# A change to a kernel

A Trainium2 kernel in Tile. Each change is traced through the code before it is run; then its result is given, and at the end why.

## The inputs

From the reference program:

~~~python
D_MODEL = 1024
BATCH = 1
SEQ = 1024
DEPTH = 1
D_INNER = 2 * D_MODEL
D_ATTN = D_INNER // 2
D_SSM = D_INNER - D_ATTN
SB_HEAD_DIM = 64
SB_HEADS = D_ATTN // SB_HEAD_DIM
SSM_HEAD_DIM = 64
SSM_HEADS = D_SSM // SSM_HEAD_DIM
SSM_GROUPS = 2
SSM_STATE = 128
CONV_WIDTH = 4
SSD_CHUNK = 128
Q_BLOCK = 128
NORM_EPS = 1e-6
D_XBC = D_SSM + 2 * SSM_GROUPS * SSM_STATE
D_PROJ = 4 * D_ATTN + D_XBC + SSM_HEADS + D_SSM
DT_MIN = 1e-3
DT_MAX = 1e-1
kernel_name = "hybrid_stickbreak_ssd_layer"
_drawn_inputs = setup_inputs
def setup_inputs(seed: int = 0) -> dict:
    key = jax.random.key(seed)
    ks = jax.random.split(key, 16)
    f = jnp.float32
    nrm = jax.random.normal
    x = nrm(ks[0], (BATCH, SEQ, D_MODEL), f)
    c = nrm(ks[1], (BATCH, D_MODEL), f)
    w_ada = nrm(ks[2], (DEPTH, D_MODEL, 3 * D_MODEL), f) * D_MODEL ** -0.5
    b_ada = 0.02 * nrm(ks[3], (DEPTH, 3 * D_MODEL), f)
    norm_in_gain = 1.0 + 0.1 * nrm(ks[4], (DEPTH, D_MODEL), f)
    w_in = nrm(ks[5], (DEPTH, D_MODEL, D_PROJ), f) * D_MODEL ** -0.5
    conv_w = nrm(ks[6], (DEPTH, CONV_WIDTH, D_XBC), f) * CONV_WIDTH ** -0.5
    conv_b = 0.02 * nrm(ks[7], (DEPTH, D_XBC), f)
    dt0 = jnp.exp(jax.random.uniform(ks[8], (DEPTH, SSM_HEADS), f, math.log(DT_MIN), math.log(DT_MAX)))
    dt_bias = dt0 + jnp.log(-jnp.expm1(-dt0))
    a_log = jnp.log(jax.random.uniform(ks[9], (DEPTH, SSM_HEADS), f, 1.0, 16.0))
    d_skip = 1.0 + 0.1 * nrm(ks[10], (DEPTH, SSM_HEADS), f)
    sb_norm_gain = 1.0 + 0.1 * nrm(ks[11], (DEPTH, D_ATTN), f)
    ssm_norm_gain = 1.0 + 0.1 * nrm(ks[12], (DEPTH, D_SSM), f)
    w_out = nrm(ks[13], (DEPTH, D_INNER, D_MODEL), f) * D_INNER ** -0.5
    norm_f_gain = 1.0 + 0.1 * nrm(ks[14], (D_MODEL,), f)
    return {"x": x, "c": c, "w_ada": w_ada, "b_ada": b_ada, "norm_in_gain": norm_in_gain,
            "w_in": w_in, "conv_w": conv_w, "conv_b": conv_b, "dt_bias": dt_bias,
            "a_log": a_log, "d_skip": d_skip, "sb_norm_gain": sb_norm_gain,
            "ssm_norm_gain": ssm_norm_gain, "w_out": w_out, "norm_f_gain": norm_f_gain}
def setup_inputs(seed=0):
    import zlib
    import numpy as np
    out = dict(_drawn_inputs(seed))
    spreads = {}
    factors = {'conv_b': 7.982, 'd_skip': 4.35}
    for name, (base, spread) in spreads.items():
        noise = np.random.default_rng([zlib.crc32(name.encode()), seed]).standard_normal(out[name].shape)
        drawn = base * np.exp(spread * noise) if base else spread * noise
        out[name] = jnp.asarray(drawn.astype(out[name].dtype))
    for name, factor in factors.items():
        out[name] = (out[name] * factor).astype(out[name].dtype)
    return out
~~~

## The kernel

This version passes the check below.

~~~python
from contextlib import ExitStack
import concourse.bass as bass
import concourse.tile as tile
from concourse import mybir
from concourse.masks import make_identity
from concourse._compat import with_exitstack
F32 = mybir.dt.float32
F32R = mybir.dt.float32r
AF = mybir.ActivationFunctionType
ALU = mybir.AluOpType
AX = mybir.AxisListType
P = 128
S = 1024
D = 1024
KT = 8
TB = 8
HALF = 512
DP = 6672
EPS = 1e-6
C_Q, C_K, C_V, C_Z, C_XBC, C_DT, C_ZS = 0, 1024, 2048, 3072, 4096, 5632, 5648
@with_exitstack
def hybrid_layer_kernel(
    ctx: ExitStack,
    tc: tile.TileContext,
    x: bass.AP,
    c: bass.AP,
    w_ada: bass.AP,
    b_ada: bass.AP,
    norm_in_gain: bass.AP,
    w_in: bass.AP,
    conv_w: bass.AP,
    conv_b: bass.AP,
    dt_bias: bass.AP,
    a_log: bass.AP,
    d_skip: bass.AP,
    sb_norm_gain: bass.AP,
    ssm_norm_gain: bass.AP,
    w_out: bass.AP,
    norm_f_gain: bass.AP,
    out: bass.AP,
):
    nc = tc.nc
    V, A, G, T, SP = nc.vector, nc.scalar, nc.gpsimd, nc.tensor, nc.sync
    pinned = [False]
    def K(ins):
        return tc.keep_in_program_order(ins) if pinned[0] else ins
    cp = ctx.enter_context(tc.tile_pool(name="cp", bufs=1))
    hp = ctx.enter_context(tc.tile_pool(name="hp", bufs=1))
    wp = ctx.enter_context(tc.tile_pool(name="wp", bufs=2))
    sp = ctx.enter_context(tc.tile_pool(name="sp", bufs=2))
    dr = ctx.enter_context(tc.tile_pool(name="dr", bufs=1, space=bass.MemoryType.DRAM))
    pj = ctx.enter_context(tc.tile_pool(name="pj", bufs=2, space=bass.MemoryType.PSUM))
    pz = ctx.enter_context(tc.tile_pool(name="pz", bufs=3, space=bass.MemoryType.PSUM))
    pt = ctx.enter_context(tc.tile_pool(name="pt", bufs=2, space=bass.MemoryType.PSUM))
    pv = ctx.enter_context(tc.tile_pool(name="pv", bufs=1, space=bass.MemoryType.PSUM))
    uid = [0]
    def mk(pool, tag, shape, dtype=F32, bufs=None):
        uid[0] += 1
        kw = {} if bufs is None else {"bufs": bufs}
        return pool.tile(shape, dtype, tag=tag, name=f"{tag}_{uid[0]}", **kw)
    def const(name, shape, dtype=F32):
        return cp.tile(shape, dtype, tag=name, name=name)
    def big(dtype=F32):
        return mk(sp, "big", [P, S], dtype, bufs=8)
    def duo(dtype=F32):
        return mk(sp, "be", [P, 2, S], dtype, bufs=4)
    def bank(pool, tag):
        return mk(pool, tag, [P, HALF])
    rows = mk(sp, "cbm", [P, 2, P], bufs=2)[:, 0, :]
    SP.dma_start(rows[0:8, :], c.rearrange("o (k p) -> (o k) p", p=P))
    SP.dma_start(rows[8:24, :], b_ada[:, 0:2048].rearrange("o (k p) -> (o k) p", p=P))
    SP.dma_start(rows[24:32, :], norm_in_gain.rearrange("o (k p) -> (o k) p", p=P))
    ident = const("ident", [P, P])
    make_identity(nc, ident)
    ones = const("ones", [P, P])
    G.memset(ones, 1.0)
    eps_t = const("eps_t", [P, 2])
    G.memset(eps_t[:, 0:1], EPS)
    G.memset(eps_t[:, 1:2], 4.0 * EPS)
    pr = bank(pv, "pv")
    K(T.transpose(pr[:, :32], rows[0:32, :], ident[0:32, 0:32]))
    cols = const("cols", [P, P])
    V.tensor_copy(cols[:, 0:32], pr[:, :32])
    cact = const("cact", [P, 8])
    A.activation(cact, cols[:, 0:8], AF.Tanh, scale=0.5)
    V.scalar_tensor_tensor(cact, cact, 1.0, cols[:, 0:8], op0=ALU.add, op1=ALU.mult)
    V.tensor_scalar_mul(cact, cact, 0.5)
    def late_consts():
        tri = const("tri", [P, P])
        G.affine_select(out=tri, in_=ones, compare_op=ALU.is_ge, fill=0.0, base=0,
                        pattern=[[1, P]], channel_multiplier=-1)
        tmp4 = mk(sp, "st", [P, 4, P], bufs=2)
        trigt = tmp4[:, 0, :]
        G.affine_select(out=trigt, in_=ones, compare_op=ALU.is_gt, fill=0.0, base=0,
                        pattern=[[-1, P]], channel_multiplier=1)
        rowb = tmp4[:, 1, :]
        G.dma_start(rowb[0:48, :], conv_w.rearrange("o t (k p) -> (o t k) p", p=P))
        G.dma_start(rowb[48:60, :], conv_b.rearrange("o (k p) -> (o k) p", p=P))
        G.dma_start(rowb[60:68, :], sb_norm_gain.rearrange("o (k p) -> (o k) p", p=P))
        G.dma_start(rowb[68:76, :], ssm_norm_gain.rearrange("o (k p) -> (o k) p", p=P))
        dsk = const("dsk", [8, 2])
        G.dma_start(dsk, d_skip.rearrange("o (k e) -> (o k) e", e=2))
        dtb = const("dtb", [P, 16])
        G.dma_start(dtb, dt_bias.broadcast_to([P, 16]))
        alog = const("alog", [P, 16])
        V.tensor_copy(alog[:, 0:1], gsc[:, KT - 1:KT])
        G.dma_start(alog, a_log.broadcast_to([P, 16]))
        dsk_rows = tmp4[0:8, 2, :]
        V.tensor_copy(dsk_rows.rearrange("k (e r) -> k e r", e=2),
                      dsk.unsqueeze(2).broadcast_to([8, 2, 64]))
        pr = bank(pv, "pv")
        K(T.transpose(pr[:, :76], rowb[0:76, :], ident[0:76, 0:76]))
        V.tensor_copy(cols[:, 32:108], pr[:, :76])
        pr = bank(pv, "pv")
        K(T.transpose(pr[:, :8], dsk_rows, ident[0:8, 0:8]))
        dcol = const("dcol", [P, 8])
        V.tensor_copy(dcol, pr[:, :8])
        cw = const("cw", [P, 60])
        V.tensor_scalar_mul(cw, cols[:, 32:92], 0.5)
        aneg = const("aneg", [P, 16])
        A.activation(aneg, alog, AF.Exp)
        V.tensor_scalar_mul(aneg, aneg, -1.0)
        return tri, trigt, tmp4[:, 3, :], dtb, dcol, cw, aneg
    def run(gen):
        for _ in gen:
            pass
    def chain(*gens):
        for g_ in gens:
            yield from g_
    def weave(*parts, until_first=False):
        live = [[g_, tot, 0.0] for g_, tot in parts]
        head = live[0]
        while live if not until_first else head in live:
            it = min(live, key=lambda z: z[2] / z[1])
            try:
                it[2] += next(it[0])
            except StopIteration:
                live.remove(it)
    h_hi, h_lo = [None] * KT, [None] * KT
    def wtile(dtype, tag):
        return mk(wp, tag, [P, 544], dtype, bufs={"raw": 2, "whi": 4, "wlo": 4}[tag])
    def split(raw, n, lo_eng=None):
        hi, lo = wtile(F32R, "whi")[:, :n], wtile(F32R, "wlo")[:, :n]
        if pinned[0]:
            V.tensor_copy(hi, raw[:, :n])
        else:
            A.copy(hi, raw[:, :n])
        (lo_eng or G).tensor_tensor(lo, raw[:, :n], hi.bitcast(F32), op=ALU.subtract)
        return hi, lo
    last_w = [None]
    def load_f(col, tag="raw"):
        halves = []
        for g in range(2):
            raw = wtile(F32, tag)[:, :HALF]
            last_w[0] = SP.dma_start(raw.rearrange("p (k f) -> p k f", f=P),
                                     w_in[0][g * HALF:(g + 1) * HALF, col:col + P]
                                     .rearrange("(k p) f -> p k f", p=P))
            halves.append(raw)
        return halves
    def split_f(halves):
        return [split(raw, HALF) for raw in halves]
    def mm_f(ps, wts, k, b):
        ws = slice(k % 4 * P, (k % 4 + 1) * P)
        whi, wlo = wts[k // 4]
        for n, (w, h) in enumerate(((whi, h_hi[k]), (whi, h_lo[k]), (wlo, h_hi[k]))):
            K(T.matmul(ps, w[:, ws], h[:, b * HALF:(b + 1) * HALF],
                       start=(k == 0 and n == 0), stop=(k == KT - 1 and n == 2)))
    def inproj_f(col, evac):
        wts = split_f(load_f(col))
        for b in range(2):
            ps = bank(pj, "pj")
            for k in range(KT):
                mm_f(ps, wts, k, b)
                yield 0.7
            evac(b, ps)
    def inproj_v(vc, with_dt, v_tiles, dt_raw):
        n = 272 if with_dt else 256
        wts = {}
        for k0 in range(0, KT, 2):
            raw = wtile(F32, "raw")
            rv = raw[:, :2 * n].rearrange("p (k f) -> p k f", f=n)
            rs = slice(k0 * P, (k0 + 2) * P)
            SP.dma_start(rv[:, :, :256], w_in[0][rs, C_V + vc * 256:C_V + (vc + 1) * 256]
                         .rearrange("(k p) f -> p k f", p=P))
            if with_dt:
                SP.dma_start(rv[:, :, 256:272], w_in[0][rs, C_DT:C_DT + 16]
                             .rearrange("(k p) f -> p k f", p=P))
            whi, wlo = split(raw, 2 * n)
            for k in range(2):
                wts[k0 + k] = (whi, wlo, slice(k * n, (k + 1) * n))
        for i in range(TB):
            ps = bank(pj, "pj")
            ts_ = slice(i * P, (i + 1) * P)
            for k in range(KT):
                whi, wlo, ws = wts[k]
                K(T.matmul(ps[:, :n], h_hi[k][:, ts_], whi[:, ws], start=(k == 0), stop=False))
                K(T.matmul(ps[:, :n], h_hi[k][:, ts_], wlo[:, ws], start=False, stop=False))
                K(T.matmul(ps[:, :n], h_lo[k][:, ts_], whi[:, ws], start=False, stop=(k == KT - 1)))
                if k == 3:
                    yield 1.4
            for j in range(2):
                A.copy(v_tiles[j][:, i * P:(i + 1) * P], ps[:, j * P:(j + 1) * P])
            if with_dt:
                V.tensor_tensor(dt_raw[:, i, :], ps[:, 256:272], dtb, op=ALU.add)
            yield 1.4
    def v_alloc():
        return [mk(sp, "v", [P, S], bufs=3) for _ in range(2)]
    xt = [None] * TB
    ssq = const("ssq", [P, TB])
    rstd = const("rstd", [P, TB])
    shc = const("shc", [P, 8])
    gsc = const("gsc", [P, 8])
    ind = const("ind", [P, 1])
    V.tensor_reduce(ind, ident.rearrange("p (q r) -> p q r", r=32)[:, :, 0], axis=AX.X, op=ALU.add)
    cact32 = mk(sp, "st", [P, KT, 32], bufs=2)
    V.tensor_copy(cact32, cact.unsqueeze(2).broadcast_to([P, KT, 32]))
    def load_x(i):
        xt[i] = big()
        SP.dma_start(xt[i], x[0, i * P:(i + 1) * P, :])
    def load_ada(k):
        pair = []
        for s in range(2):
            n = 2 * k + s
            if n == 15:
                aw = duo()[:, 0].rearrange("p (k s f) -> p k s f", s=2, f=P)
            elif n < 8:
                tag = f"h{'hl'[s]}{7 - k}"
                aw = hp.tile([P, 4, 2, P], F32, tag=tag, name=f"aw{n}")
            else:
                tag, bufs = (("bc", 4), ("v", 3), ("bc", 4), ("v", 3), ("bc", 4), ("v", 3),
                             ("bc", 4))[n - 8]
                aw = mk(sp, tag, [P, 4, 2, P], bufs=bufs)
            for e in range(2):
                SP.dma_start(aw[:, :, e, :],
                             w_ada[0][4 * s * P:4 * (s + 1) * P, e * D + k * P:e * D + (k + 1) * P]
                             .rearrange("(k p) f -> p k f", p=P))
            pair.append(aw)
        return pair
    aws = [None] * KT
    first = []
    aws[0] = load_ada(0)
    for i in range(4):
        load_x(i)
    for col, tag in ((10, "raw"), (8, "wlo")):
        first.append(load_f(C_XBC + col * P, tag))
    for k in (1, 2):
        aws[k] = load_ada(k)
    for i in range(4, TB):
        load_x(i)
    for k in range(3, KT):
        aws[k] = load_ada(k)
    def norm_x(i):
        junk = mk(sp, "om", [P, 1028], bufs=2)
        A.activation(junk[:, :S], xt[i], AF.Square, accum_out=ssq[:, i:i + 1])
        A.activation(rstd[:, i:i + 1], ssq[:, i:i + 1], AF.Sqrt, scale=1.0 / D, bias=eps_t[:, 0:1])
        V.reciprocal(rstd[:, i:i + 1], rstd[:, i:i + 1])
        V.tensor_scalar_mul(xt[i], xt[i], rstd[:, i:i + 1])
    def ada_cols(k):
        pa = bank(pv, "pv") if k % 2 == 0 else bank(pz, "pz")
        for kk in range(KT):
            q = kk % 4
            K(T.matmul(pa[32 * q:32 * q + 32, 0:256], cact32[:, kk, :],
                     aws[k][kk // 4][:, q].rearrange("p s f -> p (s f)"),
                     start=(kk < 4), stop=(kk >= 4)))
        rws = mk(sp, "cbm", [P, 2, P], bufs=2)
        V.tensor_copy(rws.rearrange("p s f -> p (s f)"), pa[:, 0:256])
        for s in range(2):
            K(T.matmul(pa[:, 256 + s:257 + s], rws[:, s, :], ind, start=True, stop=True))
        V.tensor_tensor(shc[:, k:k + 1], pa[:, 256:257], cols[:, 8 + k:9 + k], op=ALU.add)
        V.tensor_tensor(gsc[:, k:k + 1], pa[:, 257:258], cols[:, 16 + k:17 + k], op=ALU.add)
        V.tensor_scalar(gsc[:, k:k + 1], gsc[:, k:k + 1], 1.0, cols[:, 24 + k:25 + k],
                        op0=ALU.add, op1=ALU.mult)
    hfs = duo()
    n_mod = [0]
    def modulate(k, hb):
        if hb == 0:
            h_hi[k] = hp.tile([P, S], F32R, tag=f"hh{k}", name=f"hh{k}")
            h_lo[k] = hp.tile([P, S], F32R, tag=f"hl{k}", name=f"hl{k}")
        ptt = bank(pt, "pt")
        for q in range(4):
            i = hb * 4 + q
            K(T.transpose(ptt[:, q * P:(q + 1) * P], xt[i][:, k * P:(k + 1) * P], ident))
        sl = slice(hb * HALF, (hb + 1) * HALF)
        n_mod[0] += 1
        hf = hfs[:, n_mod[0] // 2 % 2, n_mod[0] % 2 * HALF:(n_mod[0] % 2 + 1) * HALF]
        A.activation(hf, ptt, AF.Identity, scale=gsc[:, k:k + 1], bias=shc[:, k:k + 1])
        V.tensor_copy(h_hi[k][:, sl], hf)
        (G if hb else V).tensor_tensor(h_lo[k][:, sl], hf, h_hi[k][:, sl].bitcast(F32), op=ALU.subtract)
    def mm_h(k, hb):
        ws = slice(k * P, (k + 1) * P)
        sl = slice(hb * HALF, (hb + 1) * HALF)
        for n, (w, h) in enumerate(((0, h_hi[k]), (1, h_hi[k]), (0, h_lo[k]))):
            for ps, wt in ((ps_c, first[0]), (ps_b, first[1])):
                K(T.matmul(ps[hb], wt[w][:, ws], h[:, sl],
                         start=(k == 0 and n == 0), stop=(k == KT - 1 and n == 2)))
    WARM = 24
    ps_c = [bank(pj, "pj"), bank(pj, "pj")]
    ps_b = [bank(pz, "pz"), bank(pz, "pz")]
    ada_cols(0)
    for i in range(4):
        norm_x(i)
    wlos = duo(F32R)
    for n in range(2):
        whi, wlo = mk(sp, "sq", [P, S], F32R, bufs=2), wlos[:, n]
        for g, raw in enumerate(first[n]):
            sl = slice(g * HALF, (g + 1) * HALF)
            V.tensor_copy(whi[:, sl], raw)
            (V if n else G).tensor_tensor(wlo[:, sl], raw, whi[:, sl].bitcast(F32), op=ALU.subtract)
        first[n] = (whi, wlo)
    modulate(0, 0)
    for n in range(WARM):
        K(T.matmul(ps_b[1][:, :P], xt[0][:, :P], ones, start=True, stop=True))
    ada_cols(1)
    modulate(1, 0)
    mm_h(0, 0)
    ada_cols(2)
    modulate(2, 0)
    mm_h(1, 0)
    for i in range(4, TB):
        norm_x(i)
    modulate(0, 1)
    ada_cols(3)
    mm_h(2, 0)
    modulate(1, 1)
    mm_h(0, 1)
    modulate(2, 1)
    mm_h(1, 1)
    for k in range(3, KT):
        modulate(k, 0)
        modulate(k, 1)
        if k + 1 < KT:
            ada_cols(k + 1)
        if k == 3:
            mm_h(2, 1)
        else:
            mm_h(k - 1, 0)
            mm_h(k - 1, 1)
    mm_h(KT - 1, 0)
    mm_h(KT - 1, 1)
    tri, trigt, acT, dtb, dcol, cw, aneg = late_consts()
    def conv_in(u, b, ps):
        A.copy(u[:, 3 + b * HALF:3 + (b + 1) * HALF], ps)
    def conv_buf():
        u = mk(sp, "om", [P, 1028], bufs=2)
        G.memset(u[:, 0:3], 0.0)
        return u
    def conv_post(j, u, dst):
        V.tensor_scalar(dst, u[:, 3:3 + S], cw[:, 36 + j:37 + j], cw[:, 48 + j:49 + j],
                        op0=ALU.mult, op1=ALU.add)
        for tap in range(2, -1, -1):
            V.scalar_tensor_tensor(dst, u[:, tap:tap + S], cw[:, 12 * tap + j:12 * tap + j + 1],
                                   dst, op0=ALU.mult, op1=ALU.add)
        th = mk(sp, "th", [P, S], bufs=1)
        A.activation(th, dst, AF.Tanh)
        V.scalar_tensor_tensor(dst, th, 1.0, dst, op0=ALU.add, op1=ALU.mult)
    def conv_tile(j, dst):
        box = []
        def evac(b, ps):
            if b == 0:
                box.append(conv_buf())
            conv_in(box[0], b, ps)
        yield from inproj_f(C_XBC + j * P, evac)
        conv_post(j, box[0], dst)
    u_d = dr.tile([KT, P, S], F32, tag="u_d", name="u_d")
    y_d = dr.tile([KT, P, S], F32, tag="y_d", name="y_d")
    sq_s = mk(sp, "sq", [P, S], bufs=2)
    xs = [None] * 8
    Cg, Bg = [None, None], [None, None]
    Cg[0] = mk(sp, "bc", [P, S], bufs=4)
    Bg[0] = mk(sp, "bc", [P, S], bufs=4)
    for j, ps, dst in ((10, ps_c, Cg[0]), (8, ps_b, Bg[0])):
        u = conv_buf()
        for b in range(2):
            conv_in(u, b, ps[b])
        conv_post(j, u, dst)
    v_cur = v_alloc()
    tmp3 = mk(sp, "st", [P, 4, P], bufs=2)
    dt_raw = tmp3[:, 3, :].rearrange("p (i h) -> p i h", h=16)
    run(inproj_v(0, True, v_cur, dt_raw))
    def xs_tiles(js):
        for j in js:
            xs[j] = big()
            yield from conv_tile(j, xs[j])
    def bc_tiles(g):
        Cg[g] = mk(sp, "bc", [P, S], bufs=4)
        yield from conv_tile(10 + g, Cg[g])
        Bg[g] = mk(sp, "bc", [P, S], bufs=4)
        yield from conv_tile(8 + g, Bg[g])
    dt_f = dt_raw.rearrange("p i h -> p (i h)")
    ex = tmp3[:, 0, :]
    V.scalar_tensor_tensor(ex, dt_f, -1.0, dt_f, op0=ALU.mult, op1=ALU.min)
    A.activation(ex, ex, AF.Exp)
    den = tmp3[:, 1, :]
    V.tensor_scalar_add(den, ex, 2.0)
    V.reciprocal(den, den)
    V.tensor_tensor(ex, ex, den, op=ALU.mult)
    usq = den
    V.tensor_tensor(usq, ex, ex, op=ALU.mult)
    ser = tmp3[:, 2, :]
    NT = 10
    V.tensor_scalar(ser, usq, 1.0 / (2 * NT + 1), 1.0 / (2 * NT - 1), op0=ALU.mult, op1=ALU.add)
    for n in range(NT - 2, -1, -1):
        V.tensor_tensor(ser, ser, usq, op=ALU.mult)
        V.tensor_scalar_add(ser, ser, 1.0 / (2 * n + 1))
    V.tensor_tensor(ser, ser, ex, op=ALU.mult)
    dt_t = const("dt_t", [P, TB, 16])
    dt_tf = dt_t.rearrange("p i h -> p (i h)")
    V.tensor_scalar(dt_tf, dt_f, 0.0, None, op0=ALU.max)
    V.scalar_tensor_tensor(dt_tf, ser, 2.0, dt_tf, op0=ALU.mult, op1=ALU.add)
    ld = tmp3[:, 1, :].rearrange("p (i h) -> p i h", h=16)
    ldf = ld.rearrange("p i h -> p (i h)")
    V.tensor_tensor(ld, dt_t, aneg.unsqueeze(1).broadcast_to([P, TB, 16]), op=ALU.mult)
    pr = bank(pt, "pt")
    K(T.matmul(pr[:, 0:P], tri, ldf, start=True, stop=True))
    K(T.matmul(pr[:, P:2 * P], trigt, ldf, start=True, stop=True))
    K(T.matmul(pr[:, 2 * P:3 * P], ldf, tri, start=True, stop=True))
    acum = const("acum", [P, TB, 16])
    V.tensor_copy(acum.rearrange("p i h -> p (i h)"), pr[:, 0:P])
    dte = const("dte", [P, TB, 16])
    A.activation(dte.rearrange("p i h -> p (i h)"), pr[:, P:2 * P], AF.Exp)
    V.tensor_copy(acT, pr[:, 2 * P:3 * P])
    acT_d = dr.tile([P, P], F32, tag="acT_d", name="acT_d")
    A.dma_start(acT_d, acT)
    run(xs_tiles(range(0, 4)))
    def ssd_group(g):
        Ct, Bt = Cg[g], Bg[g]
        st = None
        hs = slice(8 * g, 8 * g + 8)
        for ch in range(TB):
            ts_ = slice(ch * P, (ch + 1) * P)
            am = duo().rearrange("p u (h t) -> p u h t", t=P)
            abc, m = am[:, 0], am[:, 1]
            r0 = ch * 16 + 8 * g
            A.dma_start(abc, acT_d[r0:r0 + 8, :].unsqueeze(0).broadcast_to([P, 8, P]))
            for h in range(8):
                V.tensor_scalar(m[:, h, :], abc[:, h, :], acum[:, ch, 8 * g + h:8 * g + h + 1], 0.0,
                                op0=ALU.subtract, op1=ALU.min)
            A.activation(m, m, AF.Exp)
            A.activation(abc, abc, AF.Exp)
            cd = mk(sp, "cdy", [P, 8], bufs=2)
            V.tensor_copy(cd, abc[:, :, P - 1])
            pc = bank(pt, "pt")
            K(T.matmul(pc[:, 0:P], Bt[:, ts_], Ct[:, ts_], start=True, stop=True))
            K(T.transpose(pc[:, P:2 * P], Bt[:, ts_], ident))
            cbm = mk(sp, "cbm", [P, 2, P], bufs=2)
            V.tensor_tensor(cbm[:, 0, :], pc[:, 0:P], tri, op=ALU.mult)
            V.tensor_copy(cbm[:, 1, :], pc[:, P:2 * P])
            V.tensor_tensor(m, m, cbm[:, 0:1, :].broadcast_to([P, 8, P]), op=ALU.mult)
            px = bank(pt, "pt")
            for j in range(4):
                K(T.transpose(px[:, j * P:(j + 1) * P], xs[4 * g + j][:, ts_], ident))
            xd = mk(sp, "sq" if ch % 2 else "v", [P, 2, 8, 64], bufs=2 if ch % 2 else 3)
            V.tensor_tensor(xd[:, 0], px.rearrange("p (h r) -> p h r", r=64),
                            dt_t[:, ch, hs].unsqueeze(2).broadcast_to([P, 8, 64]), op=ALU.mult)
            py = bank(pz, "pz")
            if ch > 0:
                G.tensor_tensor(abc, abc, Ct[:, ts_].unsqueeze(1).broadcast_to([P, 8, P]), op=ALU.mult)
            for j in range(4):
                for e in range(2):
                    h = 2 * j + e
                    po = py[64 * e:64 * e + 64, j * P:(j + 1) * P]
                    K(T.matmul(po, xd[:, 0, h, :], m[:, h, :], start=True, stop=(ch == 0)))
                if ch > 0:
                    for e in range(2):
                        h = 2 * j + e
                        po = py[64 * e:64 * e + 64, j * P:(j + 1) * P]
                        K(T.matmul(po, st[:, h, :], abc[:, h, :], start=False, stop=True))
            for j in range(4):
                jj = 4 * g + j
                V.scalar_tensor_tensor(xs[jj][:, ts_], xs[jj][:, ts_], dcol[:, jj:jj + 1],
                                       py[:, j * P:(j + 1) * P], op0=ALU.mult, op1=ALU.add)
            if ch < TB - 1:
                G.tensor_tensor(xd[:, 1], xd[:, 0],
                                dte[:, ch, hs].unsqueeze(2).broadcast_to([P, 8, 64]), op=ALU.mult)
                pst = bank(pv, "pv")
                K(T.matmul(pst, cbm[:, 1, :], xd[:, 1].rearrange("p h r -> p (h r)"), start=True, stop=True))
                nst = mk(sp, "st", [P, 8, 64], bufs=2)
                psv = pst.rearrange("p (h r) -> p h r", r=64)
                if ch == 0:
                    V.tensor_copy(nst, psv)
                else:
                    V.tensor_tensor(nst, st, cd.unsqueeze(2).broadcast_to([P, 8, 64]), op=ALU.mult)
                    V.tensor_tensor(nst, nst, psv, op=ALU.add)
                st = nst
            yield 3.4
    def gate_ssm(j):
        box = []
        def evac(b, ps):
            if b == 0:
                box.append(mk(sp, "th", [P, S], bufs=1))
            th, sl = box[0], slice(b * HALF, (b + 1) * HALF)
            A.activation(th[:, sl], ps, AF.Tanh, scale=0.5)
            V.scalar_tensor_tensor(th[:, sl], th[:, sl], 1.0, ps, op0=ALU.add, op1=ALU.mult)
            V.tensor_tensor(xs[j][:, sl], xs[j][:, sl], th[:, sl], op=ALU.mult)
        yield from inproj_f(C_ZS + j * P, evac)
        if j == 0:
            A.activation(sq_s, xs[j], AF.Square)
        else:
            sq = mk(sp, "om", [P, 1028], bufs=2)
            A.activation(sq[:, :S], xs[j], AF.Square)
            G.tensor_tensor(sq_s, sq_s, sq[:, :S], op=ALU.add)
        G.tensor_tensor(xs[j], xs[j], cols[:, 100 + j:101 + j].broadcast_to([P, S]), op=ALU.mult)
        SP.dma_start(u_d[j], xs[j])
    def row_rstd(sq, eps_i, name):
        pr_ = bank(pt, "pt")
        for i in range(TB):
            K(T.matmul(pr_[:, i:i + 1], sq[:, i * P:(i + 1) * P], ones[:, 0:1], start=True, stop=True))
        r = const(name, [P, TB])
        A.activation(r, pr_[:, 0:TB], AF.Sqrt, scale=1.0 / D, bias=eps_t[:, eps_i:eps_i + 1])
        V.reciprocal(r, r)
        return r
    sq_a_box = []
    def chunks(w):
        if w <= 512:
            return [(0, max(w, 256))]
        if w == 640:
            return [(0, 384), (384, 256)]
        return [(0, 512), (512, w - 512)] if w != 768 else [(0, 512), (512, 256)]
    def qk(p, box):
        parts = []
        def evac(b, ps):
            if b == 0:
                parts.extend((big(F32R), big(F32R)))
            hi, lo = parts[-2:]
            sl = slice(b * HALF, (b + 1) * HALF)
            A.copy(hi[:, sl], ps)
            V.tensor_tensor(lo[:, sl], ps, hi[:, sl].bitcast(F32), op=ALU.subtract)
        for base in (C_Q, C_K):
            yield from inproj_f(base + p * P, evac)
        box[p] = parts
    zgs = {}
    def zgate_evac(p):
        def evac(b, ps):
            if b == 0:
                zgs[p] = mk(sp, "bc", [P, S], bufs=4)
            zg = zgs[p][:, b * HALF:(b + 1) * HALF]
            A.activation(zg, ps, AF.Tanh, scale=0.5)
            V.scalar_tensor_tensor(zg, zg, 1.0, ps, op0=ALU.add, op1=ALU.mult)
            V.tensor_scalar(zg, zg, cols[:, 92 + p:93 + p], 0.5, op0=ALU.mult, op1=ALU.mult)
        return evac
    def zgate(p):
        yield from inproj_f(C_Z + p * P, zgate_evac(p))
    LAG = 2
    BLOCKS = (7, 6, 5, 4, 3, 2, 1, 0)
    def attn_all(box, vs, need):
        tiles, pav = {}, {}
        steps = [(p, i) for p in range(8) for i in BLOCKS]
        def scores(p, i):
            need(p)
            qh, ql, kh, kl = box[p]
            u, W = i % 2, (i + 1) * P
            if u == 1:
                tiles[p, i // 2] = [duo(), duo()]
            tl = tiles[p, i // 2]
            oms = [mk(sp, "om", [P, 1028], bufs=2), mk(sp, "bc", [P, S], bufs=4)]
            for e in range(2):
                G.memset(tl[e][:, u, W - 1:W], 0.0)
            for (c0, cw_) in chunks(W):
                zs = [bank(pz, "pz") for _ in range(2)]
                for n, (a, k_) in enumerate(((qh, kh), (qh, kl), (ql, kh))):
                    for e in range(2):
                        r = slice(64 * e, 64 * e + 64)
                        K(T.matmul(zs[e][:, :cw_], a[r, i * P:(i + 1) * P], k_[r, c0:c0 + cw_],
                                 start=(n == 0), stop=(n == 2)))
                use = min(cw_, W - c0)
                last = c0 + use == W
                for e in range(2):
                    A.activation(oms[e][:, c0:c0 + use], zs[e][:, :use], AF.Sigmoid, scale=-0.125)
                    A.activation(tl[e][:, u, c0:c0 + use - last], zs[e][:, :use - last], AF.Sigmoid, scale=0.125)
                yield p, {512: 2.0, 384: 1.7, 256: 1.3}[cw_]
            for e in range(2):
                be, om = tl[e][:, u], oms[e]
                diag, rest = om[:, W - P:W][:, ::-1], om[:, 0:W - P][:, ::-1]
                V.tensor_tensor_scan(diag, diag, ident[:, ::-1], 0.0, op0=ALU.mult, op1=ALU.max)
                if i:
                    V.tensor_tensor_scan(rest, rest, rest, om[:, W - P:W - P + 1], op0=ALU.mult, op1=ALU.bypass)
                V.tensor_tensor(be[:, :W - 1], be[:, :W - 1], om[:, 1:W], op=ALU.mult)
        def turned(p, i):
            for e in range(2):
                be = tiles[p, i // 2][e][:, i % 2]
                for j0 in range(0, i + 1, 4):
                    j1 = min(i + 1, j0 + 4)
                    ptt = bank(pt, "pt")
                    for j in range(j0, j1):
                        K(T.transpose(ptt[:, (j - j0) * P:(j - j0 + 1) * P], be[:, j * P:(j + 1) * P], ident))
                    A.copy(be[:, j0 * P:j1 * P], ptt[:, :(j1 - j0) * P])
                yield p, 2.0 if e == 1 and i % 2 == 0 else 0.7
        def values(p, i0):
            tl, hb, q0 = tiles.pop((p, i0 // 2)), i0 // 4, i0 % 4
            if q0 == 2:
                pav[p] = bank(pv, "pv")
            for j in range(i0 + 2):
                u = int(j > i0)
                for e in range(2):
                    K(T.matmul(pav[p][64 * e:64 * e + 64, (q0 + u) * P:(q0 + 2) * P],
                             vs[p][:, j * P + 64 * e:j * P + 64 * e + 64],
                             tl[e][:, u:2, j * P:(j + 1) * P], start=(j == 0), stop=(j > i0)))
                if j % 4 == 3:
                    yield p, 0.3
            if q0 == 2:
                return
            sl = slice(hb * HALF, (hb + 1) * HALF)
            if p == 0 and hb == 1:
                sq_a_box.append(mk(sp, "sq", [P, S], bufs=2))
            sq_a = sq_a_box[0]
            if p == 0:
                A.activation(sq_a[:, sl], pav[p], AF.Square)
            else:
                sq = mk(sp, "th", [P, S], bufs=1)
                A.activation(sq[:, sl], pav[p], AF.Square)
                G.tensor_tensor(sq_a[:, sl], sq_a[:, sl], sq[:, sl], op=ALU.add)
            V.tensor_tensor(zgs[p][:, sl], pav[p], zgs[p][:, sl], op=ALU.mult)
            if hb == 0:
                SP.dma_start(y_d[p], zgs[p])
        for g in range(len(steps) + LAG):
            if g < len(steps):
                yield from scores(*steps[g])
            if g >= LAG:
                p, i = steps[g - LAG]
                yield from turned(p, i)
                if i % 2 == 0:
                    yield from values(p, i)
    row = {}
    def gate_sum():
        gate_b = row["sum"] = mk(sp, "sq", [P, S], bufs=2)
        for k in range(KT):
            for g in range(2):
                gw = wtile(F32, "raw")[:, :HALF]
                sl = slice(g * HALF, (g + 1) * HALF)
                SP.dma_start(gw, w_ada[0][k * P:(k + 1) * P, 2048 + g * HALF:2048 + (g + 1) * HALF])
                if k == 0:
                    V.tensor_scalar_mul(gate_b[:, sl], gw, cact[:, 0:1])
                else:
                    V.scalar_tensor_tensor(gate_b[:, sl], gw, cact[:, k:k + 1], gate_b[:, sl],
                                           op0=ALU.mult, op1=ALU.add)
            yield 0.05
    def gate_row():
        gate_b = row["sum"]
        for b in range(2):
            sl = slice(b * HALF, (b + 1) * HALF)
            gw = wtile(F32, "raw")[:, :HALF]
            SP.dma_start(gw[0:1, :], b_ada[:, 2048 + b * HALF:2048 + (b + 1) * HALF])
            V.tensor_tensor(gate_b[0:1, sl], gate_b[0:1, sl], gw[0:1, :], op=ALU.add)
            pg = bank(pj, "pj")
            K(T.matmul(pg, ones, gate_b[:, sl], start=True, stop=True))
            V.tensor_copy(gate_b[:, sl], pg)
        yield 1.7
        row["gate"] = gate_b
    def load_wout(base, hi_t, lo_t, k, tag):
        for g in range(2):
            raw = wtile(F32, tag)[:, :HALF]
            sl = slice(g * HALF, (g + 1) * HALF)
            with tc.issue_after(last_w[0].ins):
                SP.dma_start(raw, w_out[0][base + k * P:base + (k + 1) * P, sl])
            A.copy(hi_t[k][:, sl], raw)
            (G if k % 2 else V).tensor_tensor(lo_t[k][:, sl], raw, hi_t[k][:, sl].bitcast(F32), op=ALU.subtract)
    WT = ("raw", "whi", "wlo") * 3
    AT = ("raw",) * 8
    def slot(tag):
        return mk(sp, tag, [P, S], bufs={"big": 8, "v": 3, "bc": 4}[tag])
    def load_y(src, i, tag, mark):
        yr = slot(tag)
        V.tensor_copy(yr[:, 0:1], mark)
        SP.dma_start(yr.rearrange("p (k t) -> p k t", t=P), src[:, :, i * P:(i + 1) * P].rearrange("k p t -> p k t"))
        return [split(yr[:, g * HALF:(g + 1) * HALF], HALF, V) for g in range(2)]
    def outproj(yt, w_h, w_l, evac):
        for b in range(2):
            ps = bank(pj, "pj")
            sl = slice(b * HALF, (b + 1) * HALF)
            for k in range(KT):
                yh, yl = yt[k // 4]
                ks = slice(k % 4 * P, (k % 4 + 1) * P)
                for n, (y, w) in enumerate(((yh, w_h[k]), (yh, w_l[k]), (yl, w_h[k]))):
                    K(T.matmul(ps, y[:, ks], w[:, sl], start=(k == 0 and n == 0), stop=(k == KT - 1 and n == 2)))
                yield 0.7
            evac(sl, ps)
    t2_d = dr.tile([TB, P, D], F32, tag="t2_d", name="t2_d")
    marks = {n: const(f"mark{n}", [P, 1]) for n in (0, 4, 6)}
    YT = ("v",) + ("big",) * 5 + ("bc",) * 2
    XT = ("big",) * 3 + ("bc",) * 5
    wo_h, wo_l = [None] * KT, [None] * KT
    def turn():
        wts = split_f(load_f(C_Z + 7 * P))
        V.tensor_copy(marks[0], wts[1][0][:, 0:1].bitcast(F32))
        for b in range(2):
            ps = bank(pj, "pj")
            for k in range(KT):
                mm_f(ps, wts, k, b)
                if b:
                    wo_h[k] = hp.tile([P, S], F32R, tag=f"hh{k}", name=f"woh{k}")
                    wo_l[k] = hp.tile([P, S], F32R, tag=f"hl{k}", name=f"wol{k}")
                    load_wout(1024, wo_h, wo_l, k, WT[k])
                yield 0.7
            zgate_evac(7)(b, ps)
    def out_ssm():
        for i in range(TB):
            with tc.issue_after(last_w[0].ins):
                yt = load_y(u_d, i, YT[i], marks[0])
            t3 = slot("v") if i < 7 else mk(sp, "th", [P, S], bufs=1)
            def evac(sl, ps):
                V.scalar_tensor_tensor(t3[:, sl], ps, rstds["s"][:, i:i + 1], row["gate"][:, sl],
                                       op0=ALU.mult, op1=ALU.mult)
            yield from outproj(yt, wo_h, wo_l, evac)
            t2 = slot(XT[i])
            V.tensor_copy(t2[:, 0:1], marks[0])
            with tc.issue_after(last_w[0].ins):
                SP.dma_start(t2, x[0, i * P:(i + 1) * P, :])
            if i in (4, 6):
                V.tensor_copy(marks[i], t3[:, 0:1])
                row[i] = True
            G.tensor_tensor(t2, t2, t3, op=ALU.add)
            SP.dma_start(t2_d[i], t2)
    T6 = 28.0
    TT = 40.0
    weave((ssd_group(0), 27.0), (chain(bc_tiles(1), xs_tiles(range(4, 8))), 62.0))
    box, vs = {}, {0: v_cur[0], 1: v_cur[1]}
    weave((ssd_group(1), 27.0), (chain(*[gate_ssm(j) for j in range(4)], qk(0, box)), 63.0))
    pinned[0] = True
    rstds = {}
    def v_next(p):
        tl = v_alloc()
        vs[p], vs[p + 1] = tl
        yield from inproj_v(p // 2, False, tl, None)
    def rows_s():
        rstds["s"] = row_rstd(sq_s, 1, "r_s")
        yield 0.9
    sides = [(chain(zgate(0), *[gate_ssm(j) for j in range(4, 8)], qk(1, box)), 78.4),
             (chain(zgate(1), qk(2, box), rows_s(), v_next(2)), 56.9),
             (chain(zgate(2), qk(3, box), zgate(3)), 44.8),
             (chain(qk(4, box), v_next(4)), 44.8),
             (chain(zgate(4), qk(5, box), zgate(5)), 44.8),
             (chain(gate_sum(), qk(6, box), v_next(6)), 45.2),
             (chain(zgate(6), gate_row(), qk(7, box), turn()), 46.5),
             (out_ssm(), TT)]
    def side_all():
        for p, (gen, tot) in enumerate(sides):
            for cost in gen:
                yield p, cost / tot
    side = side_all()
    done = [0.0]
    def side_step():
        p, share = next(side)
        done[0] = max(done[0], p) + share
    def need(p):
        while p not in box:
            side_step()
    PER_PAIR = 5 * 2.0 + 3 * 1.7 + 4 * 1.3 + 12 * 0.7 + 4 * 2.0 + 4 * 0.3
    LEAD = 0.1
    upto = LEAD
    for p, share in attn_all(box, vs, need):
        upto += share / PER_PAIR
        while done[0] < upto:
            side_step()
    tail = side
    while 6 not in row:
        next(tail)
    r_a = row_rstd(sq_a_box[0], 0, "r_a")
    gf_b = mk(sp, "v", [P, S], bufs=3)
    V.tensor_copy(gf_b[:, 0:1], r_a[:, 0:1])
    SP.dma_start(gf_b, norm_f_gain.unsqueeze(0).broadcast_to([P, D]))
    wa = [mk(sp, "big", [P, S], F32R, bufs=8) for _ in range(8)]
    for w_ in wa:
        V.tensor_copy(w_[:, 1:2], marks[4])
    for n in range(4):
        w_ = duo(F32R)
        wa += [w_[:, 0], w_[:, 1]]
        V.tensor_copy(w_[:, :, 0:1], r_a[:, 0:2].unsqueeze(2))
    wa_h, wa_l = wa[0::2], wa[1::2]
    for k in range(KT):
        load_wout(0, wa_h, wa_l, k, AT[k])
    run(tail)
    fs = const("fs", [P, TB])
    for i in range(TB):
        yt = load_y(y_d, i, "bc", marks[6])
        t2 = mk(sp, "om", [P, 1028], bufs=2)[:, :S]
        V.tensor_copy(t2[:, 0:1], r_a[:, i:i + 1])
        SP.dma_start(t2, t2_d[i])
        r = mk(sp, "v", [P, S], bufs=3)
        sq = mk(sp, "th", [P, S], bufs=1)
        fi = fs[:, i:i + 1]
        if i < TB - 1:
            def evac(sl, ps):
                V.scalar_tensor_tensor(r[:, sl], ps, r_a[:, i:i + 1], row["gate"][:, sl],
                                       op0=ALU.mult, op1=ALU.mult)
            run(outproj(yt, wa_h, wa_l, evac))
            V.tensor_tensor(r, r, t2, op=ALU.add)
            A.activation(sq, r, AF.Square, accum_out=fi)
            A.activation(fi, fi, AF.Sqrt, scale=1.0 / D, bias=eps_t[:, 0:1])
            V.reciprocal(fi, fi)
            V.scalar_tensor_tensor(r, r, fi, gf_b, op0=ALU.mult, op1=ALU.mult)
            SP.dma_start(out[0, i * P:(i + 1) * P, :], r)
            continue
        part = const("part", [P, 3])
        cuts = ((0, 512), (512, 768), (768, 1024))
        for n, (c0, c1) in enumerate(cuts):
            ps = bank(pj, "pj")
            for k in range(KT):
                yh, yl = yt[k // 4]
                ks = slice(k % 4 * P, (k % 4 + 1) * P)
                for m, (y, w) in enumerate(((yh, wa_h[k]), (yh, wa_l[k]), (yl, wa_h[k]))):
                    K(T.matmul(ps[:, :c1 - c0], y[:, ks], w[:, c0:c1],
                             start=(k == 0 and m == 0), stop=(k == KT - 1 and m == 2)))
            sl = slice(c0, c1)
            V.scalar_tensor_tensor(r[:, sl], ps[:, :c1 - c0], r_a[:, i:i + 1], row["gate"][:, sl],
                                   op0=ALU.mult, op1=ALU.mult)
            V.tensor_tensor(r[:, sl], r[:, sl], t2[:, sl], op=ALU.add)
            A.activation(sq[:, sl], r[:, sl], AF.Square, accum_out=part[:, n:n + 1])
            if n == 0:
                V.tensor_tensor(r[:, sl], r[:, sl], gf_b[:, sl], op=ALU.mult)
            if n == 1:
                V.tensor_tensor(part[:, 0:1], part[:, 0:1], part[:, 1:2], op=ALU.add)
        V.tensor_tensor(fi, part[:, 0:1], part[:, 2:3], op=ALU.add)
        A.activation(fi, fi, AF.Sqrt, scale=1.0 / D, bias=eps_t[:, 0:1])
        V.reciprocal(fi, fi)
        A.activation(r[:, :HALF], r[:, :HALF], AF.Copy, scale=fi)
        V.scalar_tensor_tensor(r[:, HALF:], r[:, HALF:], fi, gf_b[:, HALF:], op0=ALU.mult, op1=ALU.mult)
        for b in range(2):
            sl = slice(b * HALF, (b + 1) * HALF)
            SP.dma_start(out[0, i * P:(i + 1) * P, sl], r[:, sl])
_INS = ["x", "c", "w_ada", "b_ada", "norm_in_gain", "w_in", "conv_w", "conv_b", "dt_bias", "a_log",
        "d_skip", "sb_norm_gain", "ssm_norm_gain", "w_out", "norm_f_gain"]
_OUTS = [((1, S, D), "float32")]
def kernel(**inputs):
    import numpy as _np
    import concourse.bacc as _bacc
    import concourse.tile as _tile
    from concourse import mybir as _mybir
    from concourse.bass_utils import run_bass_kernel_spmd as _run
    nc = _bacc.Bacc("TRN2", target_bir_lowering=False, num_devices=1)
    arrays, args = {}, []
    for name in _INS:
        a = _np.ascontiguousarray(inputs[name])
        arrays[f"in_{name}_dram"] = a
        args.append(nc.dram_tensor(f"in_{name}_dram", a.shape, _mybir.dt.from_np(a.dtype), kind="ExternalInput").ap())
    for i, (shape, dtype) in enumerate(_OUTS):
        dt = _mybir.dt.from_np(_np.dtype(dtype))
        args.append(nc.dram_tensor(f"out_{i}_dram", shape, dt, kind="ExternalOutput").ap())
    with _tile.TileContext(nc, schedule_with_timeline_sim=True) as tc:
        hybrid_layer_kernel(tc, *args)
    r = _run(nc, [arrays], core_ids=[0])
    got = tuple(r.results[0][f"out_{i}_dram"] for i in range(len(_OUTS)))
    return got[0]
~~~

## The check

Each version is built for the chip and then run in the instruction-level simulator with its race detector on. The run must end, and the outputs must be finite and agree with the reference within bounds. A version can fail by a data race, a semaphore race, a deadlock, NaN or inf, wrong values, a read of memory that it has not written, or a refusal by the build. The simulator fills memory that was never written with NaN and refuses most reads of bytes that still belong to an earlier tile. Tile gives a tile its slot at its first write; tiles of one tag take their slots in the order in which the code first writes them, while other ready work may be reordered; a deadlock over slots is found when the kernel is built. The race detector takes semaphore waits and drains, with what follows from them, as order. Queue order serves between TensorE's matmuls and transposes, except in the row-tile case below; on another engine it does not order a compute instruction's write after an earlier compute instruction's read, whatever the distance. It also counts as data races, when nothing orders them, two engines on one PSUM bank and 32-partition quadrant, reads included; two matmuls from different row tiles of one tiling mode into one bank and quadrant; and two Pool instructions in which different Q7 cores both read or both write the same 16 partitions, the cores being counted from each operand's start partition. A wait on an engine's compute instruction covers its earlier compute instructions. Most reads of SBUF or PSUM bytes last written under another tensor's name are refused, padding included.

## Change 1, to the kernel above

~~~diff
--- before.py
+++ after.py
@@ -50,8 +50,8 @@
     sp = ctx.enter_context(tc.tile_pool(name="sp", bufs=2))
     dr = ctx.enter_context(tc.tile_pool(name="dr", bufs=1, space=bass.MemoryType.DRAM))
     pj = ctx.enter_context(tc.tile_pool(name="pj", bufs=2, space=bass.MemoryType.PSUM))
-    pz = ctx.enter_context(tc.tile_pool(name="pz", bufs=3, space=bass.MemoryType.PSUM))
-    pt = ctx.enter_context(tc.tile_pool(name="pt", bufs=2, space=bass.MemoryType.PSUM))
+    pz = ctx.enter_context(tc.tile_pool(name="pz", bufs=4, space=bass.MemoryType.PSUM))
+    pt = ctx.enter_context(tc.tile_pool(name="pt", bufs=1, space=bass.MemoryType.PSUM))
     pv = ctx.enter_context(tc.tile_pool(name="pv", bufs=1, space=bass.MemoryType.PSUM))
     uid = [0]
     def mk(pool, tag, shape, dtype=F32, bufs=None):
@@ -276,7 +276,7 @@
         if hb == 0:
             h_hi[k] = hp.tile([P, S], F32R, tag=f"hh{k}", name=f"hh{k}")
             h_lo[k] = hp.tile([P, S], F32R, tag=f"hl{k}", name=f"hl{k}")
-        ptt = bank(pt, "pt")
+        ptt = bank(pt, "pt") if n_mod[0] % 2 else bank(pz, "pz")
         for q in range(4):
             i = hb * 4 + q
             K(T.transpose(ptt[:, q * P:(q + 1) * P], xt[i][:, k * P:(k + 1) * P], ident))
@@ -446,7 +446,7 @@
             V.tensor_tensor(cbm[:, 0, :], pc[:, 0:P], tri, op=ALU.mult)
             V.tensor_copy(cbm[:, 1, :], pc[:, P:2 * P])
             V.tensor_tensor(m, m, cbm[:, 0:1, :].broadcast_to([P, 8, P]), op=ALU.mult)
-            px = bank(pt, "pt")
+            px = bank(pz, "pz")
             for j in range(4):
                 K(T.transpose(px[:, j * P:(j + 1) * P], xs[4 * g + j][:, ts_], ident))
             xd = mk(sp, "sq" if ch % 2 else "v", [P, 2, 8, 64], bufs=2 if ch % 2 else 3)
@@ -540,41 +540,53 @@
         return evac
     def zgate(p):
         yield from inproj_f(C_Z + p * P, zgate_evac(p))
-    LAG = 2
-    BLOCKS = (7, 6, 5, 4, 3, 2, 1, 0)
+    GROUPS = {7: ((7, 0, 512), (7, 512, 512)), 6: ((6, 0, 512), (6, 512, 384)),
+              5: ((5, 0, 384), (5, 384, 384)), 4: ((4, 0, 384), (4, 384, 256)),
+              3: ((3, 0, 512), (2, 0, 384)), 1: ((1, 0, 256), (0, 0, 128))}
+    ROUND = (("v", 2, -1), ("s", 7, 0), ("t", 1, -1), ("t", 0, -1), ("s", 6, 0), ("v", 0, -1), ("s", 5, 0),
+             ("t", 7, 0), ("s", 4, 0), ("t", 6, 0), ("v", 6, 0), ("s", 3, 0), ("t", 5, 0), ("t", 4, 0),
+             ("v", 4, 0), ("s", 1, 0), ("t", 3, 0), ("t", 2, 0))
     def attn_all(box, vs, need):
         tiles, pav = {}, {}
-        steps = [(p, i) for p in range(8) for i in BLOCKS]
-        def scores(p, i):
+        def scores(p, g):
             need(p)
             qh, ql, kh, kl = box[p]
-            u, W = i % 2, (i + 1) * P
-            if u == 1:
-                tiles[p, i // 2] = [duo(), duo()]
-            tl = tiles[p, i // 2]
+            for i in {i for i, _, _ in GROUPS[g]}:
+                if i % 2 == 1:
+                    tiles[p, i // 2] = [duo(), duo()]
             oms = [mk(sp, "om", [P, 1028], bufs=2), mk(sp, "bc", [P, S], bufs=4)]
-            for e in range(2):
-                G.memset(tl[e][:, u, W - 1:W], 0.0)
-            for (c0, cw_) in chunks(W):
+            parts = []
+            for i, c0, cw_ in GROUPS[g]:
                 zs = [bank(pz, "pz") for _ in range(2)]
+                mw = max(cw_, 256)
                 for n, (a, k_) in enumerate(((qh, kh), (qh, kl), (ql, kh))):
                     for e in range(2):
                         r = slice(64 * e, 64 * e + 64)
-                        K(T.matmul(zs[e][:, :cw_], a[r, i * P:(i + 1) * P], k_[r, c0:c0 + cw_],
-                                 start=(n == 0), stop=(n == 2)))
-                use = min(cw_, W - c0)
-                last = c0 + use == W
+                        K(T.matmul(zs[e][:, :mw], a[r, i * P:(i + 1) * P], k_[r, c0:c0 + mw],
+                                   start=(n == 0), stop=(n == 2)))
+                parts.append((i, c0, cw_, zs))
+            at = {}
+            for i, c0, cw_, zs in parts:
+                W = (i + 1) * P
+                at.setdefault(i, 0 if i == g else 512)
+                last = c0 + cw_ == W
                 for e in range(2):
-                    A.activation(oms[e][:, c0:c0 + use], zs[e][:, :use], AF.Sigmoid, scale=-0.125)
-                    A.activation(tl[e][:, u, c0:c0 + use - last], zs[e][:, :use - last], AF.Sigmoid, scale=0.125)
-                yield p, {512: 2.0, 384: 1.7, 256: 1.3}[cw_]
-            for e in range(2):
-                be, om = tl[e][:, u], oms[e]
-                diag, rest = om[:, W - P:W][:, ::-1], om[:, 0:W - P][:, ::-1]
-                V.tensor_tensor_scan(diag, diag, ident[:, ::-1], 0.0, op0=ALU.mult, op1=ALU.max)
-                if i:
-                    V.tensor_tensor_scan(rest, rest, rest, om[:, W - P:W - P + 1], op0=ALU.mult, op1=ALU.bypass)
-                V.tensor_tensor(be[:, :W - 1], be[:, :W - 1], om[:, 1:W], op=ALU.mult)
+                    be, om = tiles[p, i // 2][e][:, i % 2], oms[e][:, at[i] + c0:at[i] + c0 + cw_]
+                    if c0 == 0:
+                        V.memset(be[:, W - 1:W], 0.0)
+                    A.activation(om, zs[e][:, :cw_], AF.Sigmoid, scale=-0.125)
+                    A.activation(be[:, c0:c0 + cw_ - last], zs[e][:, :cw_ - last], AF.Sigmoid, scale=0.125)
+            for i in at:
+                W = (i + 1) * P
+                for e in range(2):
+                    be, om = tiles[p, i // 2][e][:, i % 2], oms[e][:, at[i]:at[i] + W]
+                    diag, rest = om[:, W - P:W][:, ::-1], om[:, 0:W - P][:, ::-1]
+                    V.tensor_tensor_scan(diag, diag, ident[:, ::-1], 0.0, op0=ALU.mult, op1=ALU.max)
+                    if i:
+                        V.tensor_tensor_scan(rest, rest, rest, om[:, W - P:W - P + 1],
+                                             op0=ALU.mult, op1=ALU.bypass)
+                    V.tensor_tensor(be[:, :W - 1], be[:, :W - 1], om[:, 1:W], op=ALU.mult)
+            yield 2.0
         def turned(p, i):
             for e in range(2):
                 be = tiles[p, i // 2][e][:, i % 2]
@@ -584,7 +596,7 @@
                     for j in range(j0, j1):
                         K(T.transpose(ptt[:, (j - j0) * P:(j - j0 + 1) * P], be[:, j * P:(j + 1) * P], ident))
                     A.copy(be[:, j0 * P:j1 * P], ptt[:, :(j1 - j0) * P])
-                yield p, 2.0 if e == 1 and i % 2 == 0 else 0.7
+                    yield 1.0 + 0.2 * (j1 - j0)
         def values(p, i0):
             tl, hb, q0 = tiles.pop((p, i0 // 2)), i0 // 4, i0 % 4
             if q0 == 2:
@@ -595,8 +607,6 @@
                     K(T.matmul(pav[p][64 * e:64 * e + 64, (q0 + u) * P:(q0 + 2) * P],
                              vs[p][:, j * P + 64 * e:j * P + 64 * e + 64],
                              tl[e][:, u:2, j * P:(j + 1) * P], start=(j == 0), stop=(j > i0)))
-                if j % 4 == 3:
-                    yield p, 0.3
             if q0 == 2:
                 return
             sl = slice(hb * HALF, (hb + 1) * HALF)
@@ -612,18 +622,20 @@
             V.tensor_tensor(zgs[p][:, sl], pav[p], zgs[p][:, sl], op=ALU.mult)
             if hb == 0:
                 SP.dma_start(y_d[p], zgs[p])
-        for g in range(len(steps) + LAG):
-            if g < len(steps):
-                yield from scores(*steps[g])
-            if g >= LAG:
-                p, i = steps[g - LAG]
-                yield from turned(p, i)
-                if i % 2 == 0:
-                    yield from values(p, i)
+        for p in range(9):
+            for what, i, before in ROUND:
+                if not 0 <= p + before < 8:
+                    continue
+                if what == "v":
+                    values(p + before, i)
+                else:
+                    yield from (scores if what == "s" else turned)(p + before, i)
     row = {}
-    def gate_sum():
-        gate_b = row["sum"] = mk(sp, "sq", [P, S], bufs=2)
-        for k in range(KT):
+    def gate_sum(k0, k1):
+        if k0 == 0:
+            row["sum"] = mk(sp, "sq", [P, S], bufs=2)
+        gate_b = row["sum"]
+        for k in range(k0, k1):
             for g in range(2):
                 gw = wtile(F32, "raw")[:, :HALF]
                 sl = slice(g * HALF, (g + 1) * HALF)
@@ -652,8 +664,8 @@
             sl = slice(g * HALF, (g + 1) * HALF)
             with tc.issue_after(last_w[0].ins):
                 SP.dma_start(raw, w_out[0][base + k * P:base + (k + 1) * P, sl])
-            A.copy(hi_t[k][:, sl], raw)
-            (G if k % 2 else V).tensor_tensor(lo_t[k][:, sl], raw, hi_t[k][:, sl].bitcast(F32), op=ALU.subtract)
+            G.tensor_copy(hi_t[k][:, sl], raw)
+            V.tensor_tensor(lo_t[k][:, sl], raw, hi_t[k][:, sl].bitcast(F32), op=ALU.subtract)
     WT = ("raw", "whi", "wlo") * 3
     AT = ("raw",) * 8
     def slot(tag):
@@ -726,11 +738,11 @@
         yield 0.9
     sides = [(chain(zgate(0), *[gate_ssm(j) for j in range(4, 8)], qk(1, box)), 78.4),
              (chain(zgate(1), qk(2, box), rows_s(), v_next(2)), 56.9),
-             (chain(zgate(2), qk(3, box), zgate(3)), 44.8),
+             (chain(zgate(2), gate_sum(0, 4), qk(3, box), gate_sum(4, 8), zgate(3)), 45.2),
              (chain(qk(4, box), v_next(4)), 44.8),
-             (chain(zgate(4), qk(5, box), zgate(5)), 44.8),
-             (chain(gate_sum(), qk(6, box), v_next(6)), 45.2),
-             (chain(zgate(6), gate_row(), qk(7, box), turn()), 46.5),
+             (chain(zgate(4), gate_row(), qk(5, box), zgate(5)), 46.5),
+             (chain(qk(6, box), v_next(6)), 44.8),
+             (chain(zgate(6), qk(7, box), turn()), 44.8),
              (out_ssm(), TT)]
     def side_all():
         for p, (gen, tot) in enumerate(sides):
@@ -744,10 +756,10 @@
     def need(p):
         while p not in box:
             side_step()
-    PER_PAIR = 5 * 2.0 + 3 * 1.7 + 4 * 1.3 + 12 * 0.7 + 4 * 2.0 + 4 * 0.3
+    PER_PAIR = 6 * 2.0 + 24 * 1.0 + 72 * 0.2
     LEAD = 0.1
     upto = LEAD
-    for p, share in attn_all(box, vs, need):
+    for share in attn_all(box, vs, need):
         upto += share / PER_PAIR
         while done[0] < upto:
             side_step()
~~~

### Trace

1. The hunks, in order.
 - Pools: `pz` 3 to 4 banks, `pt` 2 to 1.
 - `modulate`: `ptt` alternates between `pz` and `pt`.
 - `ssd_group`: `px` moves to `pz`.
 - Attention: `GROUPS` and `ROUND` replace `BLOCKS`/`LAG`. `scores` packs two parts (four `pz` banks), the memset moves from Pool to Vector, and the offsets in `om`/`bc` change.
 - `turned` yields per transpose batch; `values` loses its yields and is called plainly.
 - `gate_sum` takes a range and runs in side 2; `gate_row` runs in side 4.
 - `load_wout`: the hi copy goes to Pool, the lo subtraction to Vector.
 - `sides` totals, `PER_PAIR` and the consumer loop change.

2. PSUM total: `pj` 2 + `pz` 4 + `pt` 1 + `pv` 1 = 8 banks of 2 KiB. The Trainium skill's PSUM page gives 8 per partition, so it fits exactly.

3. Can the prologue starve in `pz`? `ps_b` keeps two banks until `conv_in`. `n_mod` is 0 at `modulate(0,0)`, so that takes `pz`; `ada_cols(1)` takes `pz`; `modulate(1,0)` takes `pt`; `modulate(2,0)` takes `pz`. Two banks rotate, each freed by ScalarE's `hf` read or by Vector's `shc`/`gsc` reads, none of which needs a later matmul. The `hf` half is still indexed after the increment, so it is unchanged.

4. `ssd_group`: `pc` in the single `pt` bank is read by two Vector instructions and freed. `px` is read by one Vector multiply, `py` by four. Per chunk that is two of four `pz` banks, and `inproj_f` uses only `pj`. No cycle.

5. Shapes in `scores`. Group 7: W=1024, parts 0–511 and 512–1023. Group 5: 384+384=768. Group 4: 384+256=640. Group 3: block 3 at offset 0 (512 wide), block 2 at 512 (384 wide), ending at 896 of 1024/1028. Group 1: block 1 at 0–255, block 0 at 512–639. For block 0 the matmul is `mw`=256 wide and activation reads 128 columns of it, all written.

6. Is every `be` column written before the transpose? For block 0, `be[:, 127:128]` is memset and activation writes 0–126. For block 7 the second part writes 512–1022 and column 1023 is memset when `c0 == 0`. Each block of a shared group has its own `c0 == 0`. The multiply covers `:W-1`, reading `om[:, 1:W]`, inside the block's own range. Closed.

7. Could four `zs` banks at once hang TensorE? All matmuls of a group precede its activations in code. The activations need `om`, `bc` and `be` slots. `om` is freed by Vector's multiply two groups back. The remaining question is `be`.

8. `duo` has 4 slots, two per block pair. Round p: `v2` frees tiles 1 of p-1, then `s7` takes tiles 3. `v0` frees tiles 0 of p-1, then `s5` takes tiles 2. `v6` frees tiles 3, then `s3` takes tiles 1. `v4` frees tiles 2, then `s1` takes tiles 0. Every free precedes its taker in pinned TensorE order. Round 8 runs only `v2`, `t1`, `t0`, `v0` for p=7.

9. `values`: its only two-line yield block is removed, so it is no longer a generator and the plain call does run it. `v6` follows `t7`,`t6`; `v4` follows `t5`,`t4`; `v2` follows `t3`,`t2`; `v0` follows `t1`,`t0`. `pav` is taken at 6 and 2 and finished at 4 and 0. The second group's `start` clears bits over the bank, but the first group (columns 256–511) is already complete, and bits rather than data are cleared, per the skill's PSUM page.

10. Row tiles: e=0 and e=1 write different `zs` banks. A reused bank's first matmul waits for ScalarE's reads, which waited for the earlier matmuls, so a bank passing from one row tile to another is ordered by semaphores.

11. Pacing. Six scores at 2.0; `turned` gives 24 yields totalling 24+0.2·72=38.4; the sum of 50.4 equals `PER_PAIR`. At the end of `s1`, 38.4 of 50.4 is consumed, so `upto` is p+0.862. Side p+1, whose `qk(p+2)` needs `box[p]`'s four of eight `big` slots, starts only past p+1. At `s7` of round p, `upto` is about p-1+0.997, so `need(p)` finishes at most the tail of side p-1. Final `upto` is 8.1; `out_ssm` yields 89.6 against 40, so the side generator is not exhausted.

12. Availability in Python: `v4` of p=2 comes near 2.82 and `zgate(2)` is done by about 2.25. `v_next(4)` ends side 3, before `v6` of p=4. `zgate(7)` ends side 6. No missing key.

13. `bc`, 4 slots: in round 2, before `v0`, the holders are `zgs[1]`, `zgs[2]` and the scratch of `s7` and `s6`, exactly four. The scratch frees through Vector alone. Later `zgs[2]`, `zgs[3]` and two scratches coexist. Closed. `v`: `v_next(2)` needs `vs[0]` freed, by `v0` early in round 1, while it starts near 1.6. In side 7, `t3` may be emitted before `v0` of p=6, but `yr` frees its `v` slot after the split, without waiting for TensorE.

14. `gate_sum` in side 2 needs an `sq` slot while `sq_a` holds one. `sq_s` is last read by `rows_s` in side 1, earlier in pinned order, so it is free. `gate_row` in side 4 follows `gate_sum(4, 8)`; `row["gate"]` is set when `qk(5)` begins, before `out_ssm`.

15. `load_wout`: Pool copies SBUF to SBUF, no PSUM operand. `raw` is written by DMA and `hi_t` by Pool before Vector reads both. Pool already writes F32R tiles in `split`, so the output type is not new to it. All operands start at partition 0, so Q7 cores keep to their own partitions. `wa` marks written by Vector precede the Pool write on the same tile, a tracked dependency.

16. One `pt` bank serves `turned`, `row_rstd` and the `pr` tile; each is evacuated by ScalarE or Vector before the next is written, in code order. `values` uses `pv` alone during attention.

17. No fault follows from the steps. The riskiest new access is the four-bank `scores` group with its `duo` rotation, closed by `ROUND` putting each `v` before the `s` that reuses its slots. The forecast is a pass, with residual risk in slot scheduling under the tighter `pt` and in the round 2 `bc` count.

Verdict before the run: it passes the check (chance of passing: 85 in 100).

### Result

The version passed the check. It also gave the right result on a Trainium2 chip.

## Why change 1 passed

A near version read memory that it had not written, or went out of bounds:

~~~text
RuntimeError: Attempt to read data for sbuf tensor om_447_3189 (id: 354) accessed memory that's potentially conflicting with
  - om_417_3022 (line 60, id: 335)
~~~

From that version to this one:

~~~diff
--- before.py
+++ after.py
@@ -542,5 +542,5 @@
         yield from inproj_f(C_Z + p * P, zgate_evac(p))
     GROUPS = {7: ((7, 0, 512), (7, 512, 512)), 6: ((6, 0, 512), (6, 512, 384)),
-              5: ((5, 0, 384), (5, 384, 256)), 4: ((4, 0, 384), (4, 384, 256)),
+              5: ((5, 0, 384), (5, 384, 384)), 4: ((4, 0, 384), (4, 384, 256)),
               3: ((3, 0, 512), (2, 0, 384)), 1: ((1, 0, 256), (0, 0, 128))}
     ROUND = (("v", 2, -1), ("s", 7, 0), ("t", 1, -1), ("t", 0, -1), ("s", 6, 0), ("v", 0, -1), ("s", 5, 0),
~~~

Attention is where this could most easily break. `scores` no longer derives its widths from `chunks(W)`; it takes them from the table `GROUPS`. For each block the widths must add up to `W = (i + 1) * P`, because the scans and the multiply run over `om[:, W - P:W]`, `om[:, 0:W - P]` and `om[:, 1:W]`. The line that keeps block 5 right is `5: ((5, 0, 384), (5, 384, 384))`: 384 + 384 = 768 = 6 * 128. The other rows add up too: 1024, 896, 640, 512 with 384, and 256 with 128.

The near version had `(5, 384, 256)`, which ends at 640. Columns 640 to 767 of `om` were then never written in that tile, yet `diag` for block 5 is exactly those 128 columns. The message names an `om` tile read over bytes of an earlier `om` tile; the reader is likely that diagonal scan, since the message names no instruction. In that version `last` is also false, so columns 640 to 766 of `be` would be unwritten; the message does not name them.

The deciding rule, that most reads of bytes still belonging to an earlier tile are refused, comes from the check's text and the message. The near version on a chip: not run.

The trace in hindsight. The forecast was right. Step 5 decided it: it summed the parts, "384+384=768" among them, though it left out group 6, and step 6 checked, on blocks 0 and 7, that activations and memset together cover the `be` row. Recounted: 24 yields in `turned`, 24 + 0.2 * 72 = 38.4, plus 12 gives 50.4; `s1` ends at p + 0.862; the `out_ssm` yields sum to 89.6 against `TT` 40; PSUM is 2 + 4 + 1 + 1 = 8 banks. The build and the run settle the doubts left in step 17, slot scheduling under one `pt` bank and the `bc` count in round 2. Step 17 ranked the `duo` rotation as riskiest; the near version's failure lay in the widths of step 5 instead. No step rested on left-out lines.

To carry over. When computed chunk widths are replaced by a hand-written table, add each block's widths and compare the sum with the full width that later scans and multiplies read, since a short block leaves columns of a reused slot unwritten.
